# A change to a kernel

A Trainium2 kernel in raw Bass. Each change is traced through the code before it is run; then its result is given, and at the end why.

## The inputs

From the reference program:

~~~python
D_MODEL = 1024
BATCH = 1
SEQ = 512
DEPTH = 2
EPS = 1e-6
HEAD_DIM = 64
Q_BLOCK = 128
LRU_WIDTH = 512
LRU_BLOCKS = 8
LRU_BLOCK = LRU_WIDTH // LRU_BLOCKS
CONV_WIDTH = 4
LRU_C = 8.0
NSA_HEADS = 8
NSA_KV_GROUPS = 2
NSA_HPG = NSA_HEADS // NSA_KV_GROUPS
CMP_LEN = 32
CMP_STRIDE = 16
CMP_HIDDEN = 128
SLC_LEN = 64
SLC_TOPN = 8
WIN = 512
FORCE_SCORE = 1e4
DSA_HEADS = 16
DSA_KV_HEADS = 2
DSA_HPG = DSA_HEADS // DSA_KV_HEADS
IDX_HEADS = 8
IDX_DIM = 64
IDX_TOPK_MAX = 256
D_FF = -(-8 * D_MODEL // (3 * 256)) * 256
NSA_Q = NSA_HEADS * HEAD_DIM
NSA_KV = NSA_KV_GROUPS * HEAD_DIM
IN0_SIZES = (LRU_WIDTH, LRU_WIDTH, NSA_Q, NSA_KV, NSA_KV, NSA_KV, NSA_KV, NSA_KV, NSA_KV, NSA_HEADS * 3)
IN0 = sum(IN0_SIZES)
MIX0 = LRU_WIDTH + NSA_Q
IN1_SIZES = (DSA_HEADS * HEAD_DIM, DSA_KV_HEADS * HEAD_DIM, DSA_KV_HEADS * HEAD_DIM, IDX_HEADS * IDX_DIM, IDX_DIM, IDX_HEADS)
IN1 = sum(IN1_SIZES)
MIX1 = DSA_HEADS * HEAD_DIM
A_WIDTH = D_MODEL // 2
CHUNK = 128
BLOCK = 128
def setup_inputs(seed=0):
    out = dict(first_inputs(seed))
    for name, value in second_inputs(seed + 1).items():
        if name != "x":
            out[name + "_2"] = value
    return out
def setup_inputs(seed=0):
    import zlib
    import numpy as np
    out = dict(_drawn_inputs(seed))
    spreads = {}
    factors = {'l0_norm_mix': 3.32,
     'l0_norm_ffn': 2.95,
     'l0_mod_b': 2.993,
     'l0_conv_b': 4.936,
     'l0_lru_ba': 8.0,
     'l0_lru_bx': 8.0,
     'l0_cmp_pe_k': 7.447,
     'l0_cmp_w1_k': 2.783,
     'l0_cmp_w2_k': 2.684,
     'l1_norm_mix': 3.877,
     'l1_norm_ffn': 2.92,
     'l1_mod_b': 4.042,
     'even_norm_g_2': 3.423,
     'even_b_in_2': 3.221,
     'even_v_ln_g_2': 8.0,
     'even_v_ln_b_2': 8.0,
     'even_b_s_2': 6.364,
     'even_conv_b_2': 3.26,
     'even_conv_ln_g_2': 16.002,
     'even_conv_ln_b_2': 16.433,
     'odd_norm_g_2': 8.0,
     'ffn_norm_g_2': 3.054,
     'ffn_conv_b_2': 3.133,
     'final_norm_g_2': 8.092}
    for name, (base, spread) in spreads.items():
        noise = np.random.default_rng([zlib.crc32(name.encode()), seed]).standard_normal(out[name].shape)
        drawn = base * np.exp(spread * noise) if base else spread * noise
        out[name] = jnp.asarray(drawn.astype(out[name].dtype))
    for name, factor in factors.items():
        out[name] = (out[name] * factor).astype(out[name].dtype)
    return out
~~~

## The kernel

This version passes the check below. Parts that the changes do not touch are left out, as marked.

~~~python
from contextlib import ExitStack
import numpy as np
import concourse.bass as bass
from concourse import mybir
F32 = mybir.dt.float32
F32R = mybir.dt.float32r
ALU = mybir.AluOpType
ACT = mybir.ActivationFunctionType
AX_X = mybir.AxisListType.X
P = 128
D = 1024
T = 512
KB = D // P
QB = T // P
HD = 64
SCALE = HD ** -0.5
# ... lines 17 to 24 left out
CMP_LEN, CMP_STRIDE, NCMP = 32, 16, (T - 32) // 16 + 1
# ... lines 26 to 31 left out
HIGHEST = 3e38
# ... lines 33 to 77 left out
PROB_STEPS = 4
SCORES_AHEAD = 3
# ... lines 80 to 92 left out
def build(nc, A):
    with ExitStack() as ctx:
        base = (nc.sbuf_base + 63) // 64 * 64
        place = [base]
        def sb(name, shape, dt=F32, at=None):
            size = int(np.prod(shape[1:])) * 4
# ... lines 99 to 104 left out
        bank = [ctx.enter_context(nc.psum_tensor(f"bank{n}", [P, 512], F32)) for n in range(8)]
        FIRST_BANK = [bank[7], bank[4], bank[3], bank[7]]
        CHAIN = bank[6]
# ... lines 108 to 129 left out
        mask = sb("mask", [P, QB, T])
        blocks = sb("blocks", [P, 2, CMP_STRIDE, 64], at=mask_at)
        cmask = sb("cmask", [P, QB, 32])
        stat = sb("stat", [P, 3, 64])
# ... lines 134 to 138 left out
        small = sb("small", [P, QB, 24])
# ... lines 140 to 167 left out
        prob = s("prob", [P, PROB_STEPS, 2, T], 0)
        probT = s("probT", [P, 4, T], 16)
# ... lines 170 to 172 left out
        vdiag = g("vdiag", [P, 4, HD], 24.25)
# ... lines 174 to 189 left out
        cpT = v("cpT", [P, 2, QB, P], 12)
# ... lines 191 to 264 left out
        score_ready = sem("score_ready")
        masked_ready = sem("masked_ready")
        exp_ready = sem("exp_ready")
        pt_done = sem("pt_done")
        pt_even = sem("pt_even")
        pt_odd = sem("pt_odd")
        pv_done = sem("pv_done")
        factor_ready = sem("factor_ready")
        weights_ready = sem("weights_ready")
        ot_hi = sem("ot_hi")
        ot_lo = sem("ot_lo")
# ... lines 276 to 334 left out
        def taps_beside(p):
            start = 1 + sum(n for q, n in TAPS_WITH.items() if q < p)
            return range(start, start + TAPS_WITH.get(p, 0))
        def diag(k):
            return diag16[:, k, :] if k < 16 else diag_rest[:, k - 16, :]
        TAP_BANK = (7, None, 6, 5)
# ... lines 341 to 350 left out
        ADD_AT = [SQ_AT[r] - KB * (r > 0) - sum(q < r for q in LAST_BY_PE) for r in range(12)]
        FOLDED = (5, 7, 8, 9)
        first, second = (h_hi, h_lo), (g_hi, g_lo)
        FOLD_IN = {5: first, 7: second, 8: second, 9: first}
        UP_FROM = (first, first, second, first)
        DOWN_FROM = (second, second, first, second)
        OUT_IN = (first, first, second)
# ... lines 358 to 366 left out
                return modv[:, at:at + 1]
            return zero
        def out_gate(layer, ffn, n):
            if layer < 2:
# ... lines 371 to 433 stand in the diff
            own = SCORE_BANKS[run]
            fixed = max(EARLY[run], 1)
            return bank[4 + b] if n < fixed else bank[own[(2 * (n - fixed) + b) % len(own)]]
        @block.sync
        def _(sp_):
# ... lines 439 to 459 left out
            for p in range(P_FFN0):
                load_raw(p + RING, after=p + 1)
                m = PAIR_AT.get(p, 0)
# ... lines 463 to 481 left out
        def _(pool):
# ... lines 483 to 486 left out
            def split_from(p0, n):
                if n >= RING:
                    with pool.Fori(0, n // RING) as it:
                        for j in range(RING):
                            split_lo(it * RING + (p0 + j), (p0 + j) % RING)
# ... lines 492 to 508 stand in the diff
                pool.tensor_tensor(h_lo[:, of, :], ya[:, of, :], h_hi[:, of, :].bitcast(F32), ALU.subtract).then_inc(y_lo, 1)
            for n in range(KB // 2):
                pool.wait_ge(squares_ready, 2 * n + 2)
                pool.tensor_tensor(sq0[:, 2 * n, :], sq0[:, 2 * n, :], sq0[:, 2 * n + 1, :], ALU.add).then_inc(two_added, 1)
# ... lines 513 to 517 left out
            for p in range(P_Q1, P_OUT1):
                split_lo(p + RING, (p + RING) % RING)
                for n in (2 * (p - P_Q1), 2 * (p - P_Q1) + 1):
                    if n < 2 * len(INDEX) - IDX_HEADS:
# ... lines 522 to 525 left out
                        pool.tensor_tensor(score, irel[:, n % 4, 0:P * (i + 1)],
                                           mask[:, i, 0:P * (i + 1)] if hh == 0 else score, ALU.add).then_inc(idx_pool_added, 1)
# ... lines 528 to 546 left out
        def _(pe):
# ... lines 548 to 630 left out
            def spread(r, to, at):
                pe.wait_ge(inverse_ready, r + 1)
                for j in range(QB):
                    m = pe.matmul(to[:, P * j:P * j + P], root[:, at + j:at + j + 1].broadcast_to((P, P)), ident[:, :],
# ... lines 635 to 639 left out
            def column_sums_twice():
                pe.wait_ge(acc_ready, 5)
                for w, of in enumerate((acc, acc2)):
                    for j in range(QB):
                        m = pe.matmul(bank[4][:, QB * w + j:QB * w + j + 1], of[:, P * j:P * j + P], ones[:, 0:1],
                                      start=True, stop=True)
                m.then_inc(sums_ready, 2)
            def ffn(layer, p0, r):
                f, p = FC * layer, p0
                up, down = UP_FROM[layer], DOWN_FROM[layer]
                for n, size in enumerate(PARTS):
# ... lines 651 to 661 left out
                    panels(p + begun, 2 * size - begun, *up)
                    p += 2 * size
                    if layer == 1 and n == len(PARTS) - 1:
                        panels(p, KB, *down, size, moving=(f_lo_ready, f))
                    else:
                        two_first(p, *down, size, f)
                        panels(p + 2, KB - 2, *down, size)
# ... lines 669 to 713 stand in the diff
                    if ks[0] == 0:
                        pe.wait_ge(lo_ready, p + 1)
                        pe.wait_ge(bank_free, p - RING + 1)
                    for k in ks:
                        if k >= FIRST_OUT[run]:
                            pe.wait_ge(ot_lo, out_landed(run, k))
                        m = three(bank[slot][:, :], w_hi[:, slot, P * k:P * k + P], w_lo[:, slot, P * k:P * k + P],
                                  m_hi[:, k, :], m_lo[:, k, :], k == 0, k == KB - 1)
                    if ks[-1] == KB - 1:
                        m.then_inc(panel_done, 1)
                if last_panels is not None:
# ... lines 725 to 737 stand in the diff
                    out_part(p, range(KB - 1))
                for p in (p_out, p_out + 1):
                    out_part(p, range(KB - 1, KB))
            pe.wait_ge(csil_ready, 1)
# ... lines 742 to 755 left out
            def lru_gates(c):
                pe.wait_ge(conv_ready, c + 1)
                pe.wait_ge(lru_landed, 16)
                for w in range(2):
                    for b in range(2):
                        m = pe.matmul(bank[4 + w][HD * b:HD * b + HD, :], lruw[HD * b:HD * b + HD, w, c, :],
                                      xc[HD * b:HD * b + HD, c, :], start=True, stop=True)
# ... lines 763 to 977 left out
        def _(act):
            def split_hi(p, slot=None, landed=None):
# ... lines 980 to 986 left out
                act.activation(w_hi[:, slot, :], raw[:, slot, :], ACT.Copy).then_inc(hi_ready, 1)
            def split_hi_loop(it, p):
                split_hi(it * 4 + p, p % RING, it * 16 + 16 * (p // RING + 1))
            def square(r, n, src, scale=1.0):
                if n >= 2:
                    act.wait_ge(squares_added, ADD_AT[r] + n - 1)
                act.activation(sq[:, n % 2, :], src, ACT.Square, scale=scale).then_inc(squares_ready, 1)
            def take_root(r, width=D):
                of = bank[4][:, 0:QB]
                if r in LAST_BY_PE:
                    act.wait_ge(eight_ready, LAST_BY_PE.index(r) + 1)
                    of = root[:, 3 * QB:4 * QB]
                else:
                    act.wait_ge(sums_ready, r + 1)
                act.activation(root[:, 0:QB], of, ACT.Sqrt, bias=EPS, scale=1.0 / width).then_inc(root_ready, 1)
            def h_high(r):
                for k in range(KB):
# ... lines 1004 to 1006 left out
                    act.activation(h_hi[:, k, :], tn[:, k % 2, :], ACT.Identity, bias=shift(r, k)).then_inc(h_hi_ready, 1)
# ... lines 1008 to 1014 left out
            def project_folded(p0, r):
                for n in range(KB):
                    act.wait_ge(bank_free, p0 + n + 1)
                    act.activation(FOLD_IN[r][0][:, n, :], x[:, n, :], ACT.Copy, scale=gain(r, n)).then_inc(h_hi_ready, 1)
# ... lines 1019 to 1024 left out
            def ffn(layer, p0, r):
                f, p = FC * layer, p0
                for part, size in enumerate(PARTS):
                    with act.Fori(0, size // 2) as it:
                        for a in range(2):
# ... lines 1030 to 1039 left out
                            act.activation(DOWN_FROM[layer][0][:, it * 2 + a, :], prod[:, a, :], ACT.Copy).then_inc(f_hi_ready, 1)
                            split_hi_loop(it, p + 2 * a + 1 + RING)
                    p += 2 * size
                    f += size
                    if part < len(PARTS) - 1:
                        with act.Fori(0, KB // 4) as it:
                            for j in range(4):
                                split_hi_loop(it, p + j + RING)
                    elif layer in (0, 3):
                        project(p, r + 1)
                    else:
# ... lines 1051 to 1097 stand in the diff
            act.wait_ge(filled, 2)
            act.activation(sp[:, 1, :], sp[:, 0, :], ACT.Exp, scale=-1.0).then_inc(spexp, 1)
            act.wait_ge(x_landed, 16)
            for n in range(KB):
# ... lines 1102 to 1105 left out
            for j in range(QB):
                m = act.activation(root[:, j:j + 1], bank[j][:, 0:1], ACT.Sqrt, bias=EPS, scale=1.0 / D)
# ... lines 1108 to 1119 left out
            def copy_out(p):
# ... lines 1121 to 1129 left out
                act.activation(out, bank[p % RING][:, :], ACT.Copy).then_inc(bank_free, 1)
# ... lines 1131 to 1134 left out
            def lru_sigmoids(c):
                act.wait_ge(lgate_done, c + 1)
                act.activation(rt[:, c, 0:T], bank[4][:, :], ACT.Sigmoid, bias=col("ba", c)).then_inc(lsig_ready, 1)
                act.activation(inp[:, c, :], bank[5][:, :], ACT.Sigmoid, bias=col("bx", c)).then_inc(lsig_ready, 1)
            def lru_decays(cs):
                for c in cs:
# ... lines 1141 to 1143 left out
                    act.activation(decay[:, c % 2, :], rt[:, c, 0:T], ACT.Exp, scale=sp[:, 2, c:c + 1]).then_inc(ldecay_ready, 1)
                for c in cs:
                    act.wait_ge(ldecay_ready, c + 1)
                    act.activation(rt[:, c, 0:T], rt[:, c, 0:T], ACT.Tanh, scale=sp[:, 5, c:c + 1]).then_inc(ltanh_ready, 1)
# ... lines 1148 to 1150 left out
            for p in range(P_OUT0):
                if p == 2:
                    act.wait_ge(small_landed, 16)
                    act.activation(wg_hi[:, :, :], w_small[:, :, :], ACT.Copy).then_inc(gate_split, 1)
# ... lines 1155 to 1161 left out
                elif p == 7:
                    hidden_gelu(1)
                    act.dma_start(mask[:, :, :], A["causal"]).then_inc(masks_landed, 16)
# ... lines 1165 to 1168 left out
                elif p == 12:
                    act.wait_ge(cmax_ready, 1)
                    act.activation(cprob[:, :, :, :], cprob[:, :, :, :], ACT.Exp, scale=SCALE).then_inc(cexp_ready, 1)
# ... lines 1172 to 1199 left out
            def index_relu(n):
                i, hh = INDEX[n // 2][0], n % IDX_HEADS
                row = irel[:, n % 4, 0:P * (i + 1)]
# ... lines 1203 to 1207 left out
                act.activation(row, bank[4 + n % 4][:, 0:P * (i + 1)], ACT.Relu, scale=IDX_SCALE).then_inc(relu_ready, 1)
                if n >= IDX_HEADS:
                    act.drain()
                    act.activation(row, row, ACT.Copy, scale=small[:, i, hh:hh + 1]).then_inc(idx_scaled, 1)
            for n in range(IDX_HEADS):
                index_relu(n)
            for p in range(P_Q1, P_OUT1):
                act.wait_ge(panel_done, p + 1)
                act.activation(q1[:, p - P_Q1, :] if p < P_K1 else k1[:, :], bank[p % RING][:, :], ACT.Copy).then_inc(bank_free, 1)
# ... lines 1217 to 1233 left out
            act.activation(rb4[:, :], bank[5][:, :], ACT.Copy).then_inc(rb4_ready, 1)
# ... lines 1235 to 1242 left out
            for c in range(4):
# ... lines 1244 to 1250 left out
                act.activation(sg[:, c % 2, :], bank[p % RING][:, :], ACT.Sigmoid, bias=col("bgg", c)).then_inc(sg_ready, 1)
# ... lines 1252 to 1264 left out
            act.activation(lnst[:, :, 8:9], lnst[:, :, 7:8], ACT.Sqrt, bias=EPS).then_inc(vstd_ready, 1)
            act.wait_ge(pe_taps_done, 1)
            act.activation(cout[:, 3, :], bank[PE_TAP_BANK][:, :], ACT.Copy).then_inc(chunk3_ready, 1)
# ... lines 1268 to 1271 left out
            for c in range(4):
                act.wait_ge(bank_free, P_U + c + 1)
                act.activation(u2[:, c, :], u2[:, c, :], ACT.Gelu_apprx_tanh, bias=col("bu", c)).then_inc(u_ready, 1)
            for c in range(4):
                act.wait_ge(y_ready, LC + c + 1)
                act.activation(h_hi[:, c, :], ysp[:, c % 2, :], ACT.Copy).then_inc(y_hi, 1)
# ... lines 1278 to 1284 left out
            for c in range(4):
                act.wait_ge(cn_ready, c + 1)
                act.activation(h_hi[:, 4 + c, :], ysp[:, c % 2, :], ACT.Silu, bias=col("clnb", c))
                act.activation(ysp[:, c % 2, :], ysp[:, c % 2, :], ACT.Silu, bias=col("clnb", c)).then_inc(y_hi, 1)
            project_folded(P_OUT2, 7)
            act.dma_start(rope[:, :, :], A["rope"]).then_inc(rope_landed, 16)
            act.dma_start(mask[:, :, :], A["dilated"]).then_inc(masks_landed, 16)
            take_root(7)
            ffn(2, P_FFN2, 7)
            for p in range(P_Q3, P_V3):
# ... lines 1295 to 1300 left out
                for half in range(4):
                    of = half ^ 1
# ... lines 1303 to 1323 left out
        def _(dve):
            MUL, ADD, SUB = ALU.mult, ALU.add, ALU.subtract
# ... lines 1326 to 1332 left out
            def copy_tokens(p, out, at, times=None):
                panel_ready(p + 1)
                for half in range(2):
                    to = out[:, 2 * half:2 * half + 2, at:at + 2 * P]
                    if times is None:
                        dve.tensor_copy(to, tokens_of(p, half)).then_inc(bank_free, 1)
# ... lines 1339 to 1342 left out
            def add_square(r, n, into=None):
# ... lines 1344 to 1347 left out
                else:
                    dve.drain()
                    dve.tensor_tensor(into[:, :], into[:, :], sq[:, n % 2, :], ADD).then_inc(squares_added, 1)
# ... lines 1351 to 1353 left out
            def invert_root(r):
                dve.wait_ge(root_ready, r + 1)
                dve.reciprocal(root[:, QB:2 * QB], root[:, 0:QB]).then_inc(inverse_ready, 1)
# ... lines 1357 to 1368 left out
            def rstd_twice():
                dve.wait_ge(root_ready, 5)
                once, ratio, both = (root[:, QB * w:QB * w + QB] for w in (1, 2, 5))
                dve.reciprocal(once, root[:, 0:QB]).then_inc(inverse_ready, 1)
# ... lines 1373 to 1379 left out
                dve.tensor_tensor(both, root[:, 4 * QB:5 * QB], once, MUL).then_inc(inverse_ready, 1)
                dve.wait_ge(rstd_ready, 6)
            def norm_h(r, after_rstd=None):
# ... lines 1383 to 1386 left out
                def low(k):
                    dve.wait_ge(h_hi_ready, at + k + 1)
                    dve.scalar_tensor_tensor(out=h_lo[:, k, :], in0=tn[:, k % 2, :], scalar=shift(r, k),
                                             in1=h_hi[:, k, :].bitcast(F32), op0=ADD, op1=SUB).then_inc(h_lo_ready, 1)
# ... lines 1391 to 1400 left out
            def add_x(p, n, scale_by):
                panel_ready(p)
                dve.scalar_tensor_tensor(out=x[:, n, :], in0=bank[p % RING][:, :], scalar=scale_by, in1=x[:, n, :],
                                         op0=MUL, op1=ADD).then_inc(bank_free, 1)
# ... lines 1405 to 1414 left out
            def project_folded(layer, p0, r, is_ffn=False):
                to_hi, to_lo = FOLD_IN[r]
                dve.drain()
                def behind(n):
                    dve.wait_ge(h_hi_ready, KB * H_OF[r] + n + 1)
                    dve.drain()
                    dve.scalar_tensor_tensor(out=to_lo[:, n, :], in0=x[:, n, :], scalar=gain(r, n),
                                             in1=to_hi[:, n, :].bitcast(F32), op0=MUL, op1=SUB).then_inc(h_lo_ready, 1)
# ... lines 1423 to 1452 left out
            def ffn(layer, p0, r):
                f, p = FC * layer, p0
                to_hi, to_lo = DOWN_FROM[layer]
# ... lines 1456 to 1459 left out
                for part, size in enumerate(PARTS):
                    dve.drain()
                    with dve.Fori(0, size // 2) as it:
                        for a in range(2):
# ... lines 1464 to 1482 left out
                            dve.tensor_tensor(to_lo[:, it * 2 + a, :], prod[:, a, :], to_hi[:, it * 2 + a, :].bitcast(F32), SUB)\
# ... lines 1484 to 1488 left out
                    p += 2 * size
                    f += size
                    if part < len(PARTS) - 1:
                        for n in range(KB):
                            sum_mods(p + n + AHEAD)
                            add_x(p + n, n, out_gate(layer, True, n))
                    elif layer in (0, 3):
                        project(layer, p, r + 1, True)
                    else:
# ... lines 1498 to 1540 stand in the diff
                        copy_odd(n - SCORES_AHEAD)
                    if n >= early:
# ... lines 1543 to 1562 stand in the diff
                own = COLS[("g0mix", "g0ffn", "g1mix", "g1ffn")[r]]
                dve.scalar_tensor_tensor(out=gains[:, KB * r:KB * r + KB], in0=modv[:, at:at + KB], scalar=1.0,
                                         in1=cols[:, own:own + KB], op0=ADD, op1=MUL)
                dve.drain()
            def weighted(blocks_, n, to, used, between=None):
                w = blocks_.rearrange("p n (k m) -> p n k m", m=P)
                part = CHAIN[:, 0:n * P].rearrange("p (n m) -> p n m", m=P)
                dve.tensor_scalar(part, w[:, :, 0, :], csil[:, 0:1], None, MUL)
                for k in range(1, KB):
# ... lines 1572 to 1576 left out
                    m = dve.scalar_tensor_tensor(out=part if k < KB - 1 else to, in0=w[:, :, k, :], scalar=csil[:, k:k + 1],
                                                 in1=part, op0=MUL, op1=ADD)
# ... lines 1579 to 1583 left out
            def sum_pair(m, landed):
                for w in range(2):
                    dve.wait_ge(mod_landed[w], landed)
                    dve.scalar_tensor_tensor(out=modraw[:, w, :], in0=modraw[:, w, :], scalar=1.0, in1=crow[:, :],
                                             op0=MUL, op1=MUL, accum_out=modacc[:, w:w + 1]).then_inc(mod_summed, 1)
                dve.drain()
                at = COLS["modb"] + MOD_FIRST
                to, bias = (of.rearrange("p (n w) -> p n w", w=2)[:, m, :]
                            for of in (modv[:, MOD_FIRST:2 * MOD], cols[:, at:at + 2 * MOD - MOD_FIRST]))
                dve.tensor_tensor(to, modacc[:, :], bias, ADD)
# ... lines 1594 to 1636 left out
            def first_h(n):
                dve.wait_ge(mod_used, n + 1)
                dve.tensor_tensor(by_part(modv[:, 0:2 * KB], n), FIRST_BANK[n][:, 0:4].rearrange("p (w k) -> p w k", w=2),
                                  by_part(cols[:, COLS["modb"]:COLS["modb"] + 2 * KB], n), ADD).then_inc(first_added, 1)
# ... lines 1641 to 1651 left out
                for k in (2 * n, 2 * n + 1):
                    dve.wait_ge(h_hi_ready, k + 1)
                    dve.scalar_tensor_tensor(out=h_lo[:, k, :], in0=tn[:, k % 2, :], scalar=shift(0, k),
                                             in1=h_hi[:, k, :].bitcast(F32), op0=ADD, op1=SUB).then_inc(h_lo_ready, 1)
# ... lines 1656 to 1675 left out
            def lru_scan(c):
# ... lines 1677 to 1687 left out
                dve.tensor_tensor_scan(xc[:, c, :], a, inp[:, c, :], 0.0, MUL, ADD).then_inc(scanned, 1)
# ... lines 1689 to 1692 left out
            def lay_blocks(kv):
                dve.wait_ge(panel_done, kv + 1)
                for gr in range(2):
                    rows_ = slice(HD * gr, HD * gr + HD)
                    runs = bank[kv][rows_, :].rearrange("p (n l) -> p l n", l=CMP_STRIDE)
                    for run in range(2):
                        to = slice(HD * run, HD * run + HD)
# ... lines 1700 to 1703 left out
            top, total, factor, gated = (cst[:, w, :, :] for w in range(4))
# ... lines 1705 to 1722 left out
            def compressed_max():
# ... lines 1724 to 1736 left out
                dve.tensor_tensor(heads, heads, per_head(top), SUB).then_inc(cmax_ready, 1)
# ... lines 1738 to 1756 left out
            for p in range(P_OUT0):
# ... lines 1758 to 1763 left out
                elif p == 2:
                    dve.wait_ge(gate_split, 1)
                    dve.tensor_tensor(wg_lo[:, :, :], w_small[:, :, :], wg_hi[:, :, :].bitcast(F32), SUB).then_inc(gate_split, 1)
# ... lines 1767 to 1810 left out
            for half in range(2):
                both = tokens_of(P_V1, half)
                dve.tensor_copy(small[:, 2 * half:2 * half + 2, 0:IDX_HEADS], both[:, :, P:P + IDX_HEADS])
                dve.tensor_copy(v1t[:, 2 * half:2 * half + 2, :], both[:, :, 0:P]).then_inc(bank_free, 1)
# ... lines 1815 to 1856 left out
            def conv_taps(n, chunks):
                for _n in range(n):
# ... lines 1859 to 1867 left out
                    part = cout[:, 1, :] if c == 1 else bank[TAP_BANK[c]][:, :]
# ... lines 1869 to 2038 left out
def ffn_panels(wg, wu, wd):
    g, u, out, at = panel_arrays(wg), panel_arrays(wu), [], 0
    for size in PARTS:
        both = np.stack([g[at:at + size], u[at:at + size]], axis=1).reshape(2 * size, P, KB * P)
# ... lines 2043 to 2045 left out
def laid_out(a):
# ... lines 2047 to 2049 left out
    parts = [panel_arrays(w[:, n[k]:n[k] + P]) for k in ("kc", "vc")]
# ... lines 2051 to 2121 left out
    ends = np.arange(NCMP) * CMP_STRIDE + CMP_LEN - 1
# ... lines 2123 to 2125 left out
    half = HD // 2
# ... lines 2127 to 2144 left out
~~~

## The check

Each version is built for the chip and then run in the instruction-level simulator with its race detector on. The run must end, and the outputs must be finite and agree with the reference within bounds. A version can fail by a data race, a semaphore race, a deadlock, NaN or inf, wrong values, a read of memory that it has not written, or a refusal by the build. The simulator fills memory that was never written with NaN and refuses most reads of bytes that still belong to an earlier tile. The race detector takes semaphore waits and drains, with what follows from them, as order. Queue order serves between TensorE's matmuls and transposes, except in the row-tile case below; on another engine it does not order a compute instruction's write after an earlier compute instruction's read, whatever the distance. It also counts as data races, when nothing orders them, two engines on one PSUM bank and 32-partition quadrant, reads included; two matmuls from different row tiles of one tiling mode into one bank and quadrant; and two Pool instructions in which different Q7 cores both read or both write the same 16 partitions, the cores being counted from each operand's start partition. A wait on an engine's compute instruction covers its earlier compute instructions. Most reads of SBUF or PSUM bytes last written under another tensor's name are refused, padding included.

## Change 1, to the kernel above

~~~diff
--- before.py
+++ after.py
@@ -371,63 +371,102 @@
                 at = layer * MOD + (5 if ffn else 2) * KB + n
                 return modv[:, at:at + 1]
             return one
-        TURNS = ((QB - 1, 0), (QB - 2, 1))
-        PAIRS0 = [(i, c, br) for both in TURNS for c in range(4) for br in (1, 2) for i in both]
-        PAIRS1 = [(i, c, 0) for both in TURNS for c in range(KB) for i in both]
-        N_PAIR = len(PAIRS1)
-        assert len(PAIRS0) == N_PAIR
+        def widest(of):
+            return ((3,) + of,)
+        def ends(of):
+            return (2,) + of, (0,) + of
+        def middles(of, then):
+            return (1,) + of, (1,) + then
+        def five(of, then):
+            return [widest(of), ends(of), middles(of, then), ends(then), widest(then)]
+        UNITS0 = [u for c in range(4) for u in five((c, 1), (c, 2))]
+        UNITS1 = [u for c in range(0, KB, 2) for u in (widest((c, 0)), widest((c + 1, 0)), ends((c, 0)), ends((c + 1, 0)))]
+        UNITS1 += [middles((c, 0), (c + 1, 0)) for c in range(0, KB, 2)]
+        UNITS2 = [u for c in range(0, KB, 2) for u in five((c, 0), (c + 1, 0))]
+        UNITS = (UNITS0, UNITS1, UNITS2)
+        N_UNIT = len(UNITS0)
+        N_STEP = 4 * KB
+        assert all(len(units) == N_UNIT and sum(map(len, units)) == N_STEP for units in UNITS)
+        STEP_AT = [[sum(map(len, units[:n])) for n in range(N_UNIT + 1)] for units in UNITS]
+        def steps_of(run, n):
+            out, off = [], 0
+            for step, (i, c, br) in enumerate(UNITS[run][n], STEP_AT[run][n]):
+                out.append((step, off, i, c, br))
+                off += P * (i + 1)
+            assert off == T
+            return out
+        def masked_count(run, n, w, b):
+            at, size = STEP_AT[run][n], len(UNITS[run][n])
+            return 2 * (N_STEP * run + at) + b * size + w + 1
+        def stat_at(run, step, b):
+            return (2 * step + b) % 64
         def rows_of(b):
             return slice(HD * b, HD * b + HD)
-        def q_of(run, pair, b):
-            i, c, _ = pair
+        def q_of(run, i, c, b):
             return (q0, q1, q3)[run][rows_of(b), c, P * i:P * i + P]
-        def k_of(run, pair, b):
-            i, c, br = pair
+        def k_of(run, i, c, br, b):
             n = P * (i + 1)
             if run == 0:
                 return (ksT, kwT)[br - 1][rows_of(b), 0:n]
             return k1[rows_of(b), 0:n] if run == 1 else k3[rows_of(b), c, 0:n]
-        def place_of(pair, b):
-            c = pair[1]
-            return 2 * c + b
-        def v_of(run, pair, b, j):
-            _, c, br = pair
+        def v_of(run, c, br, b, j):
             if run == 0:
                 return vtok0[:, j, P * (br - 1) + HD * b:P * (br - 1) + HD * b + HD]
             if run == 1:
                 return v1t[:, j, HD * b:HD * b + HD]
-            at = HD * place_of(pair, b)
+            at = HD * (2 * c + b)
             return v3t[:, j, at:at + HD]
         EARLY = (1, 0, 2)
         INDEX = [(i, c) for i in reversed(range(1, QB)) for c in range(IDX_HEADS // 2)]
         FIRST_INDEX = IDX_HEADS // 2
-        GROUP = (4, 2, 2)
-        GROUPS = [N_PAIR // size for size in GROUP]
-        OT_AT = [sum(GROUPS[:run]) for run in range(3)]
         FIRST_OUT = (4, 0, 0)
-        def group_of(run, n):
-            return n // GROUP[run]
-        def group_ended(run, n):
-            return n >= 0 and n % GROUP[run] == GROUP[run] - 1
-        def blocks_of(run, n, of):
-            i = PAIRS1[n][0]
-            both = sorted(TURNS[0] if i in TURNS[0] else TURNS[1])
-            assert both[0] == min(PAIRS0[n][0], PAIRS0[n ^ 1][0])
-            return of[:, both[0]:both[1] + 1:both[1] - both[0], :]
-        def place_in_group(run, n):
-            i = (PAIRS0, PAIRS1, PAIRS1)[run][n][0]
-            return P * (1 if i >= QB // 2 else 0)
-        def group_bank(run, n):
-            return bank[4 + group_of(run, n) % 2]
-        def row_of(n, b, w):
-            return prob[:, PROB_SLOT[n % PROB_STEPS], b, 0:w]
-        def out_block(run, n, of):
-            k = FIRST_OUT[run] + (PAIRS0, PAIRS1, PAIRS1)[run][n][1]
-            return blocks_of(run, n, of[:, k, :].rearrange("p (i t) -> p i t", i=QB))
+        def out_bank(run, i, c):
+            if run == 1 and i == 1:
+                return bank[4 + c // 2 % 2]
+            return bank[4 + c % 2]
+        def out_column(run, i, c):
+            return P * (c % 2) if run == 1 and i == 1 else P * i
+        ENDED = ({4 + 5 * c: (c,) for c in range(4)},
+                 {},
+                 {5 * m + n: (2 * m + w,) for m in range(KB // 2) for w, n in enumerate((2, 4))})
+        for _c in range(0, KB, 2):
+            ENDED[1][2 * _c + 2] = ((_c, 0), (_c, 2))
+            ENDED[1][2 * _c + 3] = ((_c + 1, 0), (_c + 1, 2))
+            ENDED[1][2 * KB + _c // 2] = ((_c, 1),)
+        OT_AT = [sum(len(parts) for of in ENDED[:run] for parts in of.values()) for run in range(3)]
+        BANK_FREE = ({5 * c: c - 1 for c in range(2, 4)}, {}, {})
+        for _c in range(2, KB):
+            BANK_FREE[1][2 * (_c // 2 * 2) + _c % 2] = 2 * (_c - 1)
+            BANK_FREE[2][5 * (_c // 2) + 2 * (_c % 2)] = _c - 1
+        for _m in range(KB // 2):
+            BANK_FREE[1][2 * KB + _m] = 2 * KB - 2 + _m
+        def ended(run, n):
+            return ENDED[run].get(n, ()) if n >= 0 else ()
+        def events_until(run, n):
+            return OT_AT[run] + sum(len(parts) for at, parts in ENDED[run].items() if at <= n)
+        def out_part_of(run, part, of):
+            if run != 1:
+                return of[:, FIRST_OUT[run] + part, :]
+            c, i = part
+            if i == 1:
+                return of[:, c:c + 2, P:2 * P]
+            return of[:, c, P * i:P * i + (2 * P if i == 2 else P)]
+        def bank_part_of(run, part):
+            if run != 1:
+                return bank[4 + part % 2][:, :]
+            c, i = part
+            if i == 1:
+                return out_bank(1, 1, c)[:, 0:2 * P].rearrange("p (c t) -> p c t", c=2)
+            return out_bank(1, i, c)[:, P * i:P * i + (2 * P if i == 2 else P)]
+        def row_of(n, b, off, w):
+            return prob[:, PROB_SLOT[n % PROB_STEPS], b, off:off + w]
         def out_landed(run, k):
-            return OT_AT[run] + GROUPS[run] // 2 + k - FIRST_OUT[run] + 1
+            c = k - FIRST_OUT[run]
+            last = max(n for n in ENDED[run] if any(part == c or run == 1 and part in ((c, 1), (c - 1, 1)) and part[0] // 2 == c // 2
+                                                    for part in ENDED[run][n]))
+            return events_until(run, last)
         def odd_by_scalar(run, n):
-            return run == 0 and n % 2 == 0 or run == 1 and n < N_PAIR // 2
+            return run == 0 and n % 4 == 0 or run == 1 and n < N_UNIT // 2
         SCORE_BANKS = ((0, 1, 6, 7), (0, 1, 6, 7), (6, 7, 0, 1))
         PROB_SLOT = (0, 2, 3, 1)
         def score_bank(run, n, b):
@@ -492,17 +531,19 @@
                 for p in range(p0 + n // RING * RING, p0 + n):
                     split_lo(p, p % RING)
             def weights(run, n):
-                at = N_PAIR * run + n
-                w, u = P * ((PAIRS0, PAIRS1, PAIRS1)[run][n][0] + 1), 2 * at % 64
-                both = prob[:, PROB_SLOT[n % PROB_STEPS], :, 0:w]
-                pool.wait_ge(factor_ready, at + 1)
-                pool.tensor_tensor(both, both, stat[:, 2, u:u + 2].rearrange("p (b o) -> p b o", o=1)
-                                   .broadcast_to((P, 2, w)), ALU.mult).then_inc(weights_ready, 1)
+                steps = steps_of(run, n)
+                pool.wait_ge(factor_ready, N_UNIT * run + n + 1)
+                for step, off, i, _, _ in steps:
+                    w, u = P * (i + 1), stat_at(run, step, 0)
+                    both = prob[:, PROB_SLOT[n % PROB_STEPS], :, off:off + w]
+                    m = pool.tensor_tensor(both, both, stat[:, 2, u:u + 2].rearrange("p (b o) -> p b o", o=1)
+                                           .broadcast_to((P, 2, w)), ALU.mult)
+                m.then_inc(weights_ready, 1)
             def attention(run):
-                for n in range(EARLY[run], N_PAIR):
+                for n in range(EARLY[run], N_UNIT):
                     weights(run, n)
-                    if run == 0 and n in (8, 9, 10, 11):
-                        recurrence_low(n - 8)
+                    if run == 0 and n in (6, 7, 8, 9):
+                        recurrence_low(n - 6)
             def recurrence_low(c):
                 pool.wait_ge(y_hi, c + 1)
                 of = (2, 3, 0, 1)[c]
@@ -669,45 +710,47 @@
                     p += KB
                     f += size
             def attention(run, p_out, last_panels=None):
-                pairs_, at = (PAIRS0, PAIRS1, PAIRS1)[run], N_PAIR * run
+                at = N_UNIT * run
                 def scores(n):
                     if run == 0 and n == 0:
                         pe.wait_ge(bank_free, P_VS)
                         pe.wait_ge(cpt_copied, 2)
                     if 0 < n < EARLY[run]:
-                        pe.wait_ge(masked_ready, 2 * at + 2 * n)
+                        pe.wait_ge(masked_ready, masked_count(run, n, 0, 0) - 1)
                     elif n > max(EARLY[run], 1):
-                        pe.wait_ge(masked_ready, 2 * (at + n) + 2 - len(SCORE_BANKS[run]))
-                    w = P * (pairs_[n][0] + 1)
-                    for b in range(2):
-                        pe.matmul(score_bank(run, n, b)[:, 0:w], q_of(run, pairs_[n], b), k_of(run, pairs_[n], b),
-                                  start=True, stop=True).then_inc(score_ready, 1)
+                        pe.wait_ge(masked_ready, masked_count(run, n - 1, 0, 0) - 1)
+                    for w, (_, off, i, c, br) in enumerate(steps_of(run, n)):
+                        for b in range(2):
+                            m = pe.matmul(score_bank(run, n, b)[:, off:off + P * (i + 1)], q_of(run, i, c, b),
+                                          k_of(run, i, c, br, b), start=True, stop=True)
+                            if w == len(UNITS[run][n]) - 1:
+                                m.then_inc(score_ready, 1)
                 def turn(n):
                     pe.wait_ge(weights_ready, at + n + 1)
                     for b, copied in enumerate((pt_even, pt_odd)):
                         if n:
                             pe.wait_ge(copied, at + n)
-                        for j in range(pairs_[n][0] + 1):
+                        for j in range(QB):
                             m = pe.transpose(bank[2 + b][:, P * j:P * j + P],
                                              prob[:, PROB_SLOT[n % PROB_STEPS], b, P * j:P * j + P], ident[:, :])
                         m.then_inc(pt_done, 1)
                 def values(n):
-                    g, out, at_col = group_of(run, n), group_bank(run, n), place_in_group(run, n)
-                    if n % GROUP[run] == 0 and g >= 2:
-                        pe.wait_ge(ot_lo, OT_AT[run] + g - 1)
-                    i, c, br = pairs_[n]
-                    if run == 0 and n % GROUP[run] == 0:
+                    if n in BANK_FREE[run]:
+                        pe.wait_ge(ot_lo, events_until(run, BANK_FREE[run][n]) if run == 1 else OT_AT[run] + BANK_FREE[run][n])
+                    if run == 0 and n % 5 == 0:
+                        c = n // 5
                         for b in range(2):
-                            pe.matmul(out[rows_of(b), 0:2 * P].rearrange("p (i t) -> p i t", i=2),
-                                      vdiag[:, 2 * (c % 2) + b, :], blocks_of(run, n, cpT[:, c // 2, :, :]),
-                                      start=True, stop=False)
+                            pe.matmul(out_bank(0, 0, c)[rows_of(b), :].rearrange("p (i t) -> p i t", i=QB),
+                                      vdiag[:, 2 * (c % 2) + b, :], cpT[:, c // 2, :, :], start=True, stop=False)
                     pe.wait_ge(pt_even, at + n + 1)
                     pe.wait_ge(pt_odd, at + n + 1)
-                    for j in range(i + 1):
-                        for b in range(2):
-                            m = pe.matmul(out[rows_of(b), at_col:at_col + P], v_of(run, pairs_[n], b, j),
-                                          probT[:, 2 * (n % 2) + b, P * j:P * j + P], start=(run > 0 and j == 0),
-                                          stop=(j == i and (run > 0 or group_ended(run, n))))
+                    for _, off, i, c, br in steps_of(run, n):
+                        out, to = out_bank(run, i, c), out_column(run, i, c)
+                        for j in range(i + 1):
+                            for b in range(2):
+                                m = pe.matmul(out[rows_of(b), to:to + P], v_of(run, c, br, b, j),
+                                              probT[:, 2 * (n % 2) + b, off + P * j:off + P * j + P],
+                                              start=(run > 0 and j == 0), stop=(j == i and (run > 0 or n % 5 == 4)))
                     m.then_inc(pv_done, 1)
                 def out_part(p, ks):
                     slot, (m_hi, m_lo) = p % RING, OUT_IN[run]
@@ -725,13 +768,13 @@
                     last_panels(lambda j: scores(j // 2) if j in range(0, 2 * EARLY[run], 2) else None)
                 for n in range(EARLY[run], SCORES_AHEAD):
                     scores(n)
-                for n in range(N_PAIR):
-                    if n + SCORES_AHEAD < N_PAIR:
+                for n in range(N_UNIT):
+                    if n + SCORES_AHEAD < N_UNIT:
                         scores(n + SCORES_AHEAD)
                     turn(n)
                     if n:
                         values(n - 1)
-                values(N_PAIR - 1)
+                values(N_UNIT - 1)
                 if run == 0:
                     pe.wait_ge(y_lo, LC)
                 for p in (p_out, p_out + 1):
@@ -1051,47 +1094,43 @@
                         project_folded(p, 5 if layer == 1 else 8)
                     p += KB
             def exponentials(run, n):
-                w = P * ((PAIRS0, PAIRS1, PAIRS1)[run][n][0] + 1)
                 for b in range(2):
-                    u = 2 * (N_PAIR * run + n) + b
-                    row = row_of(n, b, w)
-                    act.wait_ge(masked_ready, u + 1)
-                    act.activation(row, row, ACT.Exp, bias=stat[:, 0, u % 64:u % 64 + 1], scale=-1.0,
-                                   accum_out=stat[:, 1, u % 64:u % 64 + 1]).then_inc(exp_ready, 1)
+                    for w, (step, off, i, _, _) in enumerate(steps_of(run, n)):
+                        u, row = stat_at(run, step, b), row_of(n, b, off, P * (i + 1))
+                        act.wait_ge(masked_ready, masked_count(run, n, w, b))
+                        act.activation(row, row, ACT.Exp, bias=stat[:, 0, u:u + 1], scale=-1.0,
+                                       accum_out=stat[:, 1, u:u + 1]).then_inc(exp_ready, 1)
             def attention(run):
-                pairs_, at = (PAIRS0, PAIRS1, PAIRS1)[run], N_PAIR * run
+                at = N_UNIT * run
                 def copy_even(n):
                     act.wait_ge(pt_done, 2 * (at + n) + 1)
                     if n >= 2:
                         act.wait_ge(pv_done, at + n - 1)
-                    w = P * (pairs_[n][0] + 1)
-                    act.activation(probT[:, 2 * (n % 2), 0:w], bank[2][:, 0:w], ACT.Copy).then_inc(pt_even, 1)
+                    act.activation(probT[:, 2 * (n % 2), :], bank[2][:, :], ACT.Copy).then_inc(pt_even, 1)
                     if odd_by_scalar(run, n):
                         act.wait_ge(pt_done, 2 * (at + n) + 2)
-                        act.activation(probT[:, 2 * (n % 2) + 1, 0:w], bank[3][:, 0:w], ACT.Copy).then_inc(pt_odd, 1)
+                        act.activation(probT[:, 2 * (n % 2) + 1, :], bank[3][:, :], ACT.Copy).then_inc(pt_odd, 1)
                 def recurrence_high(c):
                     act.wait_ge(y_ready, c + 1)
                     of = (2, 3, 0, 1)[c]
                     act.activation(h_hi[:, of, :], ya[:, of, :], ACT.Copy).then_inc(y_hi, 1)
                 def out_high(n):
-                    act.wait_ge(pv_done, at + n + 1)
-                    act.activation(out_block(run, n, OUT_IN[run][0]),
-                                   group_bank(run, n)[:, 0:2 * P].rearrange("p (i t) -> p i t", i=2), ACT.Copy)\
-                        .then_inc(ot_hi, 1)
-                for n in range(N_PAIR):
+                    for part in ended(run, n):
+                        act.wait_ge(pv_done, at + n + 1)
+                        act.activation(out_part_of(run, part, OUT_IN[run][0]), bank_part_of(run, part), ACT.Copy)\
+                            .then_inc(ot_hi, 1)
+                for n in range(N_UNIT):
                     if n >= SCORES_AHEAD:
                         copy_even(n - SCORES_AHEAD)
                     if n >= EARLY[run]:
                         exponentials(run, n)
-                    if run == 0 and n in (5, 6, 7, 8):
-                        recurrence_high(n - 5)
-                    if group_ended(run, n - SCORES_AHEAD - 1):
-                        out_high(n - SCORES_AHEAD - 1)
-                for n in range(N_PAIR - SCORES_AHEAD, N_PAIR):
+                    if run == 0 and n in (4, 5, 6, 7):
+                        recurrence_high(n - 4)
+                    out_high(n - SCORES_AHEAD - 1)
+                for n in range(N_UNIT - SCORES_AHEAD, N_UNIT):
                     copy_even(n)
-                    if group_ended(run, n - 1):
-                        out_high(n - 1)
-                out_high(N_PAIR - 1)
+                    out_high(n - 1)
+                out_high(N_UNIT - 1)
             act.dma_start(ident[:, :], A["ident"]).then_inc(consts_landed, 16)
             act.wait_ge(consts_landed, 32)
             act.activation(csil[:, :], cols[:, COLS["c"]:COLS["c"] + KB], ACT.Silu).then_inc(csil_ready, 1)
@@ -1498,43 +1537,43 @@
                         project_folded(layer, p, 5 if layer == 1 else 8, True)
                     p += KB
             def masked(run, n, b):
-                i, u = (PAIRS0, PAIRS1, PAIRS1)[run][n][0], 2 * (N_PAIR * run + n) + b
-                w = P * (i + 1)
-                dve.wait_ge(score_ready, u + 1)
+                dve.wait_ge(score_ready, 2 * (N_UNIT * run + n) + b + 1)
                 if n >= PROB_STEPS:
-                    dve.wait_ge(pt_done, u - b - 2 * PROB_STEPS + 2)
-                dve.tensor_tensor_reduce(row_of(n, b, w), score_bank(run, n, b)[:, 0:w], mask[:, i, 0:w],
-                                         -SCALE, HIGHEST, ADD, ALU.min, stat[:, 0, u % 64:u % 64 + 1])\
-                    .then_inc(masked_ready, 1)
+                    dve.wait_ge(pt_done, 2 * (N_UNIT * run + n - PROB_STEPS) + 2)
+                for step, off, i, _, _ in steps_of(run, n):
+                    w, u = P * (i + 1), stat_at(run, step, b)
+                    dve.tensor_tensor_reduce(row_of(n, b, off, w), score_bank(run, n, b)[:, off:off + w], mask[:, i, 0:w],
+                                             -SCALE, HIGHEST, ADD, ALU.min, stat[:, 0, u:u + 1])\
+                        .then_inc(masked_ready, 1)
             def invert(run, n):
-                at = N_PAIR * run + n
-                u = 2 * at % 64
-                dve.wait_ge(exp_ready, 2 * at + 2)
-                factor = stat[:, 2, u:u + 2]
-                m = dve.reciprocal(factor, stat[:, 1, u:u + 2])
+                steps = steps_of(run, n)
+                u = stat_at(run, steps[0][0], 0)
+                dve.wait_ge(exp_ready, masked_count(run, n, len(steps) - 1, 1))
+                m = dve.reciprocal(stat[:, 2, u:u + 2 * len(steps)], stat[:, 1, u:u + 2 * len(steps)])
                 if run == 0:
-                    i, c, br = PAIRS0[n]
-                    gate = small[:, i, :].rearrange("p (b c n) -> p c n b", b=2, n=3)[:, c, br, :]
                     dve.drain()
-                    m = dve.tensor_tensor(factor, factor, gate, MUL)
+                    for step, _, i, c, br in steps:
+                        u = stat_at(run, step, 0)
+                        gate = small[:, i, :].rearrange("p (b c n) -> p c n b", b=2, n=3)[:, c, br, :]
+                        m = dve.tensor_tensor(stat[:, 2, u:u + 2], stat[:, 2, u:u + 2], gate, MUL)
                 m.then_inc(factor_ready, 1)
             def attention(run, beside=None, times=0):
-                pairs_, at = (PAIRS0, PAIRS1, PAIRS1)[run], N_PAIR * run
-                half = N_PAIR // 2 - 1
+                at = N_UNIT * run
+                until = 2 * KB - 2
                 def copy_odd(n):
                     dve.wait_ge(pt_done, 2 * (at + n) + 2)
                     if n >= 2:
                         dve.wait_ge(pv_done, at + n - 1)
-                    w = P * (pairs_[n][0] + 1)
-                    dve.tensor_copy(probT[:, 2 * (n % 2) + 1, 0:w], bank[3][:, 0:w]).then_inc(pt_odd, 1)
+                    dve.tensor_copy(probT[:, 2 * (n % 2) + 1, :], bank[3][:, :]).then_inc(pt_odd, 1)
                 def out_low(n):
-                    dve.wait_ge(ot_hi, OT_AT[run] + group_of(run, n) + 1)
                     to_hi, to_lo = OUT_IN[run]
-                    dve.tensor_tensor(out_block(run, n, to_lo),
-                                      group_bank(run, n)[:, 0:2 * P].rearrange("p (i t) -> p i t", i=2),
-                                      out_block(run, n, to_hi).bitcast(F32), SUB).then_inc(ot_lo, 1)
+                    if ended(run, n):
+                        dve.wait_ge(ot_hi, events_until(run, n))
+                    for part in ended(run, n):
+                        dve.tensor_tensor(out_part_of(run, part, to_lo), bank_part_of(run, part),
+                                          out_part_of(run, part, to_hi).bitcast(F32), SUB).then_inc(ot_lo, 1)
                 early = EARLY[run]
-                for n in range(N_PAIR):
+                for n in range(N_UNIT):
                     if n >= early:
                         masked(run, n, 0)
                     if n >= SCORES_AHEAD and not odd_by_scalar(run, n - SCORES_AHEAD):
@@ -1543,20 +1582,19 @@
                         masked(run, n, 1)
                     if n > early:
                         invert(run, n - 1)
-                    if group_ended(run, n - SCORES_AHEAD - 2):
-                        out_low(n - SCORES_AHEAD - 2)
+                    out_low(n - SCORES_AHEAD - 2)
                     if run == 0 and n in (0, 1):
                         recurrence_gated(n)
-                    if run == 1 and n < half:
-                        for _ in range((n + 1) * times // half - n * times // half):
+                    if run == 1 and n < until:
+                        for _ in range((n + 1) * times // until - n * times // until):
                             beside()
-                invert(run, N_PAIR - 1)
-                for n in range(N_PAIR - SCORES_AHEAD, N_PAIR):
+                invert(run, N_UNIT - 1)
+                for n in range(N_UNIT - SCORES_AHEAD, N_UNIT):
                     if not odd_by_scalar(run, n):
                         copy_odd(n)
-                    if group_ended(run, n - 2):
-                        out_low(n - 2)
-                out_low(N_PAIR - 1)
+                    out_low(n - 2)
+                out_low(N_UNIT - 2)
+                out_low(N_UNIT - 1)
                 dve.drain()
             def set_gains(r):
                 at = (r // 2) * MOD + (1 if r % 2 == 0 else 4) * KB
~~~

### Trace

1. Hunks in order.
   - Tables: `PAIRS*` become `UNITS*`, and the banks, columns, `ENDED`, `BANK_FREE`, `OT_AT` and `out_landed` are rebuilt.
   - Pool `weights`: one multiply per step on `prob` and `stat[:,2]`; `recurrence_low` moves to n=6..9.
   - PE `scores`, `turn`, `values`: banks 0,1,6,7 for scores, 2,3 for transposes, 4,5 for outputs.
   - PE loop bounds become `N_UNIT`.
   - ACT `exponentials`, copies, `out_high`: `exp_ready`, `pt_even`, `pt_odd`, `ot_hi`.
   - DVE `masked`, `invert`, `copy_odd`, `out_low`: `masked_ready`, `factor_ready`, `ot_lo`; the `beside` share runs to `until`.

2. Table sums. `five` gives widths 512, 384+128, 256+256, 128+384, 512, so every unit fills 512 columns and `assert off == T` holds. Runs 0 and 2 have 4 times 5 = 20 units and 4 times 8 = 32 steps. Run 1 has 16 units with 24 steps plus 4 middles with 8 steps, also 20 and 32. The asserts pass, and `2 * step + b` stays within 64.

3. Do masked and exp counts match the waits? DVE increments once per step, all of b=0 and then all of b=1. `masked_count` is `2*(32*run+at) + b*size + w + 1`. Run 0, unit 1 (at=1, size 2): b=0 gives 3,4 and b=1 gives 5,6. ACT waits in that order. `invert` waits for 6 exps, which is all of units 0 and 1. Last, run 2 unit 19: at=31, size 1, b=1 gives 2*95+2 = 192 = 3*64. The counts close.

4. Can PE overwrite a score bank still being read? Unit n reuses the banks of n-2. `masked_count(run, n - 1, 0, 0) - 1` is every mask of units below n-1, so n-2 is finished. Run 2, n=1 waits for 2*(64+1) = 130, both masks of one-step unit 0. `score_ready` rises only on the last step's matmul of each b, and the check lets that cover PE's earlier matmuls. The two b row tiles keep separate banks, since every bank list keeps parity.

5. Banks 4/5 hold a run's first scores and then outputs. `values(0)` is issued after `scores(4)`, which waits for all masks below unit 3. That includes run 2's early units 0 and 1, so no read remains.

6. Run 0 accumulation. At n%5==0 two matmuls with `start=True` write 64 partitions each by 512 columns. The Trainium skill's PSUM page says such a matmul clears bits over the bank and the written quadrants; the two b halves own different quadrants. All later matmuls for that c use `start=False`, so both branches add to the compressed term. c=0 finishes at unit 4, and c=2 reopens bank 4 at unit 10 after `ot_lo` >= 1.

7. Run 1 accumulation. Each (i,c,b) starts at j=0 and ends before another group opens in that bank and quadrants; a cleared bit leaves finished data intact. Unit 0 fills columns 384:512 of bank 4 and unit 2 fills 256:384 and 0:128. `ENDED[1][2]` then reads (0,0) and (0,2), the latter 256 wide. Middles 16..19 use bank `4 + c//2%2`, columns 0:128 and 128:256, read as two c blocks. Destination `of[:, c:c+2, P:2*P]` has the same [P,2,128] shape.

8. Is run 1 bank reuse guarded? c=2 at unit 4 waits for events until unit 2 (c=0 done). c=3 at 5 waits until 4, which covers unit 3. c=7 at 13 waits until 12, covering 11. Middles 16, 17, 18, 19 wait until 14, 15, 16, 17, the previous users of the same bank. Run 2: c=2 at 5 needs event 1 (unit 2), c=3 first writes bank 5 at unit 7 and needs event 2 (unit 4). ACT and DVE do not share a bank: `out_low` waits for all `ot_hi` of its unit, and the next fill of that bank waits for `ot_lo`.

9. Could the distance of two units deadlock? `values(4)` sits in PE trip 5 and needs `out_low(2)`, in DVE trip 7. That trip needs `scores(7)` (PE trip 4), `turn(4)` if it copies, `values(2)`, and ACT's `out_high(2)` in trip 6, which needs `copy_even(3)` and `exponentials(6)`. None needs PE trip 5. Tail: `values(18)` in trip 19 needs `out_low(16)`, behind `copy_odd(18)`, which needs `turn(18)` and `values(16)`, both earlier; ACT reaches `out_high(16)` after `copy_even(17)`. `values(19)` needs `out_low(17)`, behind `copy_odd(19)`, which needs `turn(19)` and `values(17)`. No cycle.

10. Event totals: run 0 has 4, run 1 has 4*5 = 20, run 2 has 8, so `OT_AT` = [0,4,24]. ACT covers units 0..15 in the loop and 16..19 after; DVE 0..14, then 15,16,17, then 18 and 19. `out_landed(1, 6)` finds unit 19, giving 24; odd c finds (c-1,1). Each comes after the chunk's other parts.

11. `prob` and `probT`. All four transposes read written columns, because units fill 512. `masked` for unit n waits for `pt_done` 2*(at+n-4)+2, and copies into `probT` wait for `values(n-2)`. `copy_odd` and ACT split on the same `odd_by_scalar`.

12. `stat`. The reciprocal spans 2 or 4 adjacent columns; run 0 drains before the in-place gate products on disjoint columns, and the last one signals. Pool's two products touch disjoint columns, and each core keeps its own partitions. ACT's rewrite of `stat[:,1]` in the next run follows a `masked_ready` issued after the old reciprocal.

13. Recurrence: ACT waits for `y_ready` at n=4..7, after DVE's trips 0 and 1; Pool waits for `y_hi` at 6..9. Earlier issue is still guarded.

14. Run 1 reads `mask[:, 2, :]` at unit 2, where it used to be read from pair 16 on. Is that row final by then? What `beside` writes is left out. The share ends at n=13 and block 1 is first read at unit 16, which suits work confined to i=1. The printed lines do not settle i=2. A DVE write made before the attention would be ordered by `invert(1, 0)`, whose `exp_ready` wait follows an earlier `masked_ready`.

15. Weighing. Counts, banks, columns and waits close on the printed lines. The riskiest new access is PE's rewrite of output banks 4/5 two units after their end, closed by `pe.wait_ge(ot_lo, events_until(run, BANK_FREE[run][n]) ...)`. The remaining doubt is the unseen `beside` and the early calls. The forecast is a pass.

Verdict before the run: it passes the check (chance of passing: 77 in 100).

### Result

The version passed the check. It also gave the right result on a Trainium2 chip.

## Why change 1 passed

A near version failed with a data race:

~~~text
PsumBankConflict: PSUM bank conflict (core 0): DVE READ(bank4) and the earlier Activation READ(bank4) both use PSUM bank 4, partitions 0-31, and nothing orders them: the earlier instruction is Activation instruction #441 and engine DVE is only synchronized with Activation instructions through #440.
Prior Instruction I-11660 : ACT Activation wait:S[pv_done]>=23 out=[dt.float32r@h_hi_50_set+256:[[4096, 128], [1, 256]]] in=[dt.float32@bank4_set+256:[[512, 128], [1, 256]], 0, 1, 0] func=ActivationFunctionType.Copy  update:S[ot_hi]++1
[cut]
~~~

From that version to this one:

~~~diff
--- before.py
+++ after.py
@@ -1568,6 +1568,7 @@
                 def out_low(n):
                     to_hi, to_lo = OUT_IN[run]
-                    for w, part in enumerate(ended(run, n)):
-                        dve.wait_ge(ot_hi, events_until(run, n - 1) + w + 1)
+                    if ended(run, n):
+                        dve.wait_ge(ot_hi, events_until(run, n))
+                    for part in ended(run, n):
                         dve.tensor_tensor(out_part_of(run, part, to_lo), bank_part_of(run, part),
                                           out_part_of(run, part, to_hi).bitcast(F32), SUB).then_inc(ot_lo, 1)
~~~

The place most easily broken is run 1's `out_low`, where one unit ends with two parts in one bank. `ENDED[1][2]` is `((0, 0), (0, 2))`, and `bank_part_of` puts both in `bank[4]`: columns 0:128 and 256:512. ACT reads them in two instructions, one `ot_hi` each.

The near version waited for `events_until(run, n - 1) + w + 1`. With `OT_AT[1]` = 4, its first wait for unit 2 is 5, which covers only ACT's copy of (0, 0). DVE could then read bank 4 while ACT still read columns 256:512. The message shows that: the ACT instruction is `I-11660`, with `pv_done` >= 23 = 20+2+1 and offset +256, and DVE is synchronised only through #440, not #441. DVE's part is likely (0, 0), since its instruction is not printed.

This version waits once for `events_until(run, n)` = 6, so both ACT reads are over before DVE's first. The deciding rule is the check's, and the Trainium skill's PSUM page agrees: ScalarE and VectorE reads of one bank and quadrant collide, even at disjoint columns. The later refill by PE is held by the `ot_lo` wait in `values`.

The trace in hindsight. The forecast was right. Step 8 decided it: "`out_low` waits for all `ot_hi` of its unit" is exactly what separates this version from the near one, although step 15 named the refill of banks 4/5 as the riskiest access. One detail of step 2 is false: `ends` returns `(2,) + of` first, so the fourth unit of `five` is 384+128, not 128+384. It still fills 512 columns, and no later step rests on that order.

Recounted: unit 1 of run 0 gives 3,4 and 5,6; the last count is 192; the event totals are 4, 20 and 8; `out_landed(1, 6)` is 24.

Step 14 rested on left-out lines, since what `beside` writes to `mask` is not printed. The pass settles in the simulator that reading `mask[:, 2, :]` from unit 2 is ordered and gives right values, and the chip run gave the right result too. It also settles step 9's search for a cycle.

To carry over. When one unit now ends with several parts in the same PSUM bank, check that the second engine waits for all of the first engine's reads of that bank, not only the read of its own columns.
